# A change to a kernel

A Trainium2 kernel in raw Bass. Each change is traced through the code before it is run; then its result is given, and at the end why.

## The inputs

From the reference program:

~~~python
D_MODEL = 1024
BATCH = 1
SEQ = 512
DEPTH = 1
RET_HEADS = 4
RET_DK = 64
RET_DV = 128
RET_CHUNK = 128
DSA_HEADS = 8
DSA_KV_HEADS = 2
DSA_HD = 64
IDX_HEADS = 8
IDX_HD = 64
TOPK_MAX = 256
Q_BLOCK = 128
N_EXPERTS = 32
TOP_K = 4
D_EXPERT = D_MODEL
SWIGLU_LIMIT = 7.0
SWIGLU_ALPHA = 1.702
MOE_BLOCK = 128
EPS = 1e-6
RET_W = RET_HEADS * RET_DV
DSA_W = DSA_HEADS * DSA_HD
MIX_W = RET_W + DSA_W
IN_SPLITS = (RET_HEADS * RET_DK,
             RET_HEADS * RET_DK,
             RET_W,
             RET_W,
             DSA_HEADS * DSA_HD,
             DSA_KV_HEADS * DSA_HD,
             DSA_KV_HEADS * DSA_HD,
             IDX_HEADS * IDX_HD,
             IDX_HD,
             IDX_HEADS)
IN_COLS = sum(IN_SPLITS)
kernel_name = 'hybrid_retention_dsa_moe_layer'
_drawn_inputs = setup_inputs
def setup_inputs(seed: int = 0) -> dict:
    key = jax.random.key(seed)
    ks = jax.random.split(key, 16)
    f32 = jnp.float32
    def nrm(k, shape, scale):
        return jax.random.normal(k, shape, f32) * scale
    return {
        'x': nrm(ks[0], (BATCH, SEQ, D_MODEL), 1.0),
        'c': nrm(ks[1], (BATCH, D_MODEL), 1.0),
        'ada_w': nrm(ks[2], (DEPTH, D_MODEL, 6 * D_MODEL), 0.5 * D_MODEL ** -0.5),
        'ada_b': nrm(ks[3], (DEPTH, 6 * D_MODEL), 0.02),
        'norm1_g': 1.0 + nrm(ks[4], (DEPTH, D_MODEL), 0.02),
        'w_in': nrm(ks[5], (DEPTH, D_MODEL, IN_COLS), D_MODEL ** -0.5),
        'mix_scale': 1.0 + nrm(ks[6], (DEPTH, MIX_W), 0.02),
        'w_o': nrm(ks[7], (DEPTH, MIX_W, D_MODEL), MIX_W ** -0.5),
        'norm2_g': 1.0 + nrm(ks[8], (DEPTH, D_MODEL), 0.02),
        'router_w': nrm(ks[9], (DEPTH, D_MODEL, N_EXPERTS), D_MODEL ** -0.5),
        'router_b': nrm(ks[10], (DEPTH, N_EXPERTS), 0.01),
        'w_gu': nrm(ks[11], (DEPTH, N_EXPERTS, D_MODEL, 2 * D_EXPERT), D_MODEL ** -0.5),
        'b_gu': nrm(ks[12], (DEPTH, N_EXPERTS, 2 * D_EXPERT), 0.01),
        'w_down': nrm(ks[13], (DEPTH, N_EXPERTS, D_EXPERT, D_MODEL), D_EXPERT ** -0.5),
        'b_down': nrm(ks[14], (DEPTH, N_EXPERTS, D_MODEL), 0.01),
        'final_g': 1.0 + nrm(ks[15], (D_MODEL,), 0.02),
    }
def setup_inputs(seed=0):
    import zlib
    import numpy as np
    out = dict(_drawn_inputs(seed))
    spreads = {}
    factors = {'norm1_g': 3.105,
     'mix_scale': 6.937,
     'norm2_g': 11.527,
     'router_b': 21.462,
     'b_gu': 43.538,
     'b_down': 180.167,
     'final_g': 22.802}
    for name, (base, spread) in spreads.items():
        noise = np.random.default_rng([zlib.crc32(name.encode()), seed]).standard_normal(out[name].shape)
        drawn = base * np.exp(spread * noise) if base else spread * noise
        out[name] = __import__('jax').numpy.asarray(drawn.astype(out[name].dtype))
    for name, factor in factors.items():
        out[name] = (out[name] * factor).astype(out[name].dtype)
    return out
~~~

## The kernel

This version passes the check below. Parts that the changes do not touch are left out, as marked.

~~~python
import math
from contextlib import ExitStack
import numpy as np
import concourse.bass as bass
from concourse import mybir
ALU = mybir.AluOpType
ACT = mybir.ActivationFunctionType
AX = mybir.AxisListType
F32 = mybir.dt.float32
F32R = mybir.dt.float32r
BF16 = mybir.dt.bfloat16
I32 = mybir.dt.int32
U32 = mybir.dt.uint32
P = 128
D = 1024
S = 512
T = S // P
# ... lines 18 to 23 left out
E = 32
K = 4
# ... lines 26 to 37 left out
SLOT = 2048
SLOTS = 6
# ... lines 40 to 42 left out
GU, DN = 8, 4
CHUNKS = GU + DN
PARTS = 4
HALF = SLOT // 2
AHEAD = 4
# ... lines 48 to 75 left out
SUM_BANKS = [2, 4, 6, 0]
TURN_LAG, VALUE_LAG = 2, 3
OUT_UNITS = [(t, n, two) for t in range(T) for n in range(4) for two in range(2)]
# ... lines 79 to 85 stand in the diff
LOAD_RANK = [ORDER[:p].count("H") if m == "H" else N_WIDE + ORDER[:p].count("L") for p, m in enumerate(ORDER)]
def wide(i):
    return i >= E or ORDER[i] == "H"
def chunk_wide(n):
    i, c = divmod(n + DN, CHUNKS)
    if n < GU:
        return wide(0)
    return wide(i) if i < E and c < GU else wide(i - 1)
MAIN_CHUNKS = CHUNKS * E
SPLIT_CHUNKS = [n for n in range(MAIN_CHUNKS) if chunk_wide(n)]
RAW_CHUNKS = MAIN_CHUNKS - len(SPLIT_CHUNKS)
def splits_before(n):
    if isinstance(n, int) and n < MAIN_CHUNKS:
        return sum(m < n for m in SPLIT_CHUNKS)
    return n - RAW_CHUNKS
def wides_before(i):
    return ORDER[:i].count("H") if isinstance(i, int) and i <= E else i - N_NARROW
def narrows_before(i):
    return ORDER[:i].count("L")
SPLIT_EVERY = 3
H_DVE = 5
def build(nc, x, c, ada_w, ada_b, norm1_g, w_in, mix_scale, w_o, norm2_g, router_w, router_b,
# ... lines 108 to 116 left out
    b_rows_dram = nc.dram_tensor("b_rows_parts", (4, E, 256), F32, kind="Internal").ap()
    gate_dram = nc.dram_tensor("gate_rows", (S * K, 1), F32, kind="Internal").ap()
    ctx = ExitStack()
    with ctx:
        def sb(name, shape, dt=F32):
            return ctx.enter_context(nc.sbuf_tensor(name, shape, dt))
        def sem(name):
            return ctx.enter_context(nc.semaphore(name))
        banks = ctx.enter_context(nc.psum_tensor("bank", [P, 4096], F32))
        bank = [banks[:, 512 * i:512 * i + 512] for i in range(8)]
        ring = sb("ring", [P, SLOTS * SLOT])
        xs = sb("xs", [P, T, D])
# ... lines 129 to 131 left out
        def view(at, *dims):
            n = int(np.prod(dims))
            assert at + n <= AREA, (at, dims)
            v = area[:, at:at + n]
            if len(dims) == 2:
                v = v.rearrange("p (a b) -> p a b", a=dims[0])
            if len(dims) == 3:
                v = v.rearrange("p (a b c) -> p a b c", a=dims[0], b=dims[1])
            return v
# ... lines 141 to 167 left out
        g_row = view(17408, D)
        tmp = view(7168, 512)
        xn2 = view(0, T, D)
# ... lines 171 to 176 left out
        zeros = view(8256, S // 2).bitcast(BF16)
        xg = view(16384, D)
        xgT = view(4608, KD, P)
# ... lines 180 to 186 stand in the diff
        beyond = view(15888, NARROW)
        sg = view(13312, D)
        act = view(17408, D)
        g2_row = view(9216, D)
# ... lines 191 to 197 stand in the diff
        dist = sb("dist", [P, S])
        future = sb("future", [P, S])
        iota_p = dist[:, 0:P]
        after = dist[:, P:2 * P]
# ... lines 202 to 234 left out
        sidx = sb("sidx", [P, 1], U32)
# ... lines 236 to 238 left out
        prT = nc.alloc_sbuf_tensor_at("prT", [P, 6, T, P], F32, offset=-(-nc.sbuf_base // 32) * 32)
        e_hi = sb("e_hi", [P, PARTS, SLOT], F32R)
        tail_at = area_at + (nc.sbuf_base - area_at) % 512
        e_lo_at = [nc.sbuf_base, nc.sbuf_base + 4 * SLOT, tail_at, tail_at + 4 * SLOT]
        e_lo = [nc.alloc_sbuf_tensor_at(f"e_lo{n}", [P, SLOT], F32R, offset=at) for n, at in enumerate(e_lo_at)]
        act_hi = nc.alloc_sbuf_tensor_at("act_hi", [P, KD, P], F32R, offset=tail_at + 4 * 5632)
        act_lo = nc.alloc_sbuf_tensor_at("act_lo", [P, KD, P], F32R, offset=tail_at + 4 * 6656)
        with ExitStack() as first:
            h_lo = first.enter_context(nc.sbuf_tensor("h_lo", [P, KD, S], F32R))
            h_hi = first.enter_context(nc.sbuf_tensor("h_hi", [P, KD, S], F32R))
            beyond_h = -(-nc.sbuf_base // 32) * 32
        ring_more = sb("ring_more", [P, 2 * SLOT])
        b_raw = ring_more[:, 0:512]
        b_part = ring_more[:, 768:768 + 3 * 256].bitcast(BF16).rearrange("p (j n) -> p j n", j=3)
        with ExitStack() as second:
            hT = second.enter_context(nc.sbuf_tensor("hT", [P, KD, S], F32))
# ... lines 255 to 267 stand in the diff
        gate_rows = routes[:, 640:768]
        hotC = routes[:, 512:640].rearrange("p (n e) -> p n e", e=E)
        hot32 = routes[:, 1024:1152].rearrange("p (t e) -> p t e", e=E)
        gate, gate_last = future[:, 65:66], future[:, 67:68]
# ... lines 272 to 275 left out
        dst_i, tok_i = routes[:, 1632:1680].bitcast(I32), routes[:, 1680:1736].bitcast(I32)
# ... lines 277 to 281 left out
        hi_ready, lo_ready, chunk_used = sem("hi_ready"), sem("lo_ready"), sem("chunk_used")
        bias_used, upper_moved, order_consts = sem("bias_used"), sem("upper_moved"), sem("order_consts")
# ... lines 284 to 321 left out
        tables_ready, bias_in, bias_stored = sem("tables_ready"), sem("bias_in"), sem("bias_stored")
        gidx_ready, gathered = sem("gidx_ready"), sem("gathered")
# ... lines 324 to 330 stand in the diff
        xt_full, xt_taken, at_full = sem("xt_full"), sem("xt_taken"), sem("at_full")
        ahi_ready, alo_ready = sem("ahi_ready"), sem("alo_ready")
        up_ready, glu_ready, act_ready, y_ready = sem("up_ready"), sem("glu_ready"), sem("act_ready"), sem("y_ready")
        all_scattered = sem("all_scattered")
        last_rows_in = sem("last_rows_in")
        y_in = [sem(f"y_in{t}") for t in range(T)]
        gates_ready, gates_stored, gate_in = sem("gates_ready"), sem("gates_stored"), sem("gate_in")
        sum_stored, aidx_ready = sem("sum_stored"), sem("aidx_ready")
        last_root, out_ready, out_done = sem("last_root"), sem("out_ready"), sem("out_done")
        def of_head(sums, h):
            return sums[:].rearrange("p (n h) -> p h n", h=RH)[:, h, :]
        def slot(n):
            s = n % SLOTS
            return ring[:, s * SLOT:(s + 1) * SLOT]
# ... lines 345 to 375 left out
        class Opening:
            def __init__(self, i):
                self.i, self.n0 = i, CHUNKS * i
            def at(self, c):
                return self.n0 + c
# ... lines 381 to 385 left out
        class Later:
            def __init__(self, i):
                self.i = i
            def at(self, c):
                return self.i * CHUNKS + (c - DN)
            def raw_slot(self, c):
                return c % SLOTS
            def landed(self, c):
                s = c % SLOTS
                return raw_in[s], self.i * 32 + 16 * (c // SLOTS + (1 if s >= 4 else 0))
        def rows_of(t):
            rows = ring[:, t * K * D:(t + 1) * K * D] if t < T - 1 else ring_more[:]
# ... lines 398 to 403 stand in the diff
            if isinstance(i, int) and i < E:
                return g_rows_in[i % 2], 64 * (i // 2 + 1)
# ... lines 406 to 408 left out
        def _(sp):
# ... lines 410 to 414 left out
            for t in range(T):
                sp.dma_start(xs[:, t, :], x[t * P:(t + 1) * P, :]).then_inc(x_in[t], 16)
# ... lines 417 to 468 left out
            def raw_free(period, c):
                before = period.at(c) - SLOTS
                if isinstance(before, int) and before < MAIN_CHUNKS and not chunk_wide(before):
                    sp.wait_ge(chunk_used, before + 1)
                else:
                    sp.wait_ge(lo_ready, splits_before(before) + 1)
# ... lines 475 to 501 left out
            def gate_up_chunks(i, e):
                period = Later(i)
                for c in range(GU):
                    raw_free(period, c)
                    gu_chunk(period, c, e)
                    if c == 4 and not isinstance(i, int):
                        up_bias(i, e)
            def down_chunks(i, e_before):
                period = Later(i)
                for q in range(DN):
                    raw_free(period, GU + q)
                    down_chunk(period, GU + q, q, e_before)
            def closing(i, e_before):
                period = Later(i)
                for q in range(DN):
                    raw_free(period, q)
                    down_chunk(period, q, q, e_before)
            sp.wait_ge(act_taken, A_RV + 2 * T)
            for g in range(4):
# ... lines 521 to 526 stand in the diff
                if i == 1:
                    sp.wait_ge(tables_ready, 1)
                if i + 1 < E:
                    e_next = sp.value_load(expert_at[0:1, i + 1:i + 2], min_val=0, max_val=E - 1)
# ... lines 531 to 539 stand in the diff
                opening(E, e_first)
                with sp.Fori(E + 1, ITEMS) as i:
                    e = sp.value_load(over_i[0:1, bass.ds(i - E, 1)], min_val=0, max_val=E - 1)
                    e_before = sp.value_load(over_i[0:1, bass.ds(i - (E + 1), 1)], min_val=0, max_val=E - 1)
                    gate_up_chunks(i, e)
                    down_chunks(i, e_before)
# ... lines 546 to 554 stand in the diff
            for n in range(2 * T):
                t, cols = n // 2, half_cols(n)
                sp.wait_ge(out_ready, n + 1)
                sp.dma_start(out[t * P:(t + 1) * P, cols], xs[:, t, cols]).then_inc(out_done, 16)
            sp.wait_ge(out_done, 16 * 2 * T)
        @block.gpsimd
        def _(pool):
            steps = [0]
            def done(ins):
                steps[0] += 1
                ins.then_inc(pool_step, 1)
                pool.wait_ge(pool_step, steps[0])
# ... lines 567 to 569 left out
            done(nc.gpsimd.affine_select(out=ident[:], in_=ones[:], compare_op=ALU.is_equal, fill=0.0, base=0,
# ... lines 571 to 639 left out
            pool.dma_start(g2_row, g_dram[1].partition_broadcast(P)).then_inc(last_rows_in, 16)
            pool.dma_start(fg_row, final_g.partition_broadcast(P)).then_inc(last_rows_in, 16)
            for t in range(T):
# ... lines 643 to 645 left out
                pool.dma_start(sum_dram[t * P:(t + 1) * P, :], xs[:, t, :]).then_inc(sum_stored, 16)
# ... lines 647 to 656 left out
            for g in range(4):
                rows = slice(32 * g, 32 * g + 32)
                nc.gpsimd.tensor_tensor(b_down_cols[rows, :], b_down_cols[rows, :], g2_row[rows, 256 * g:256 * g + 256],
                                        ALU.mult).then_inc(b_down_ready, 1)
                pool.wait_ge(b_down_ready, g + 1)
            pool.dma_start(b_rows_dram.rearrange("g e n -> (g e) n"), b_down_cols).then_inc(b_rows_stored, 16)
            def take_rows(nxt):
                pool.tensor_copy(gidx[:].bitcast(I32), tok_i[:, nxt]).then_inc(gidx_ready, 1)
# ... lines 665 to 668 left out
            take_rows(slice(1, 2))
# ... lines 670 to 673 left out
            def load_gates(before, into):
                pool.tensor_copy(sidx[:].bitcast(I32), dst_i[:, before]).then_inc(sidx_ready, 1)
                pool.wait_ge(sidx_ready, 1)
                pool.indirect_dma_start(out=into, out_offset=None, in_=gate_dram,
# ... lines 678 to 715 stand in the diff
            pool.wait_ge(gates_stored, 16)
            pool.wait_ge(sum_stored, 16 * T)
            steady(1)
            with pool.Fori(2, E - 1) as i:
                steady(i)
            n_over = pool.value_load(over_i[0:1, 16:17], min_val=0, max_val=OVER)
# ... lines 722 to 736 stand in the diff
        def _(a):
            steps = [0]
            def done(ins):
                steps[0] += 1
                ins.then_inc(act_step, 1)
                a.wait_ge(act_step, steps[0])
            def copy(dst, src, scale=1.0):
                return nc.scalar.activation(dst, src, ACT.Copy, scale=scale)
# ... lines 745 to 748 left out
            for t in range(T):
                a.wait_ge(x_in[t], 16)
                done(nc.scalar.activation(xn[:, t, :], xs[:, t, :], ACT.Square, accum_out=ss[:, t:t + 1]))
            a.wait_ge(consts_ready, 1)
            copy(nmax[:, 0, 0:1], ident[:, 0:1]).then_inc(y_ready, 1)
            nc.scalar.activation(rt[:, 0:T], ss[:, 0:T], ACT.Sqrt, scale=1.0 / D, bias=epsc[:]).then_inc(rms_root, 1)
            a.wait_ge(rms_inv, 1)
            for t in range(T):
                copy(xn[:, t, :], xs[:, t, :], ri[:, t:t + 1]).then_inc(xn_ready, 1)
            j = A_VEC
            a.wait_ge(act_full, j + 1)
            copy(vecT[:], abank(j)[:, 0:72]).then_inc(act_taken, 1)
            def w_hi_part(h):
# ... lines 762 to 768 left out
                copy(split_half(w_hi, h), w_half(h)).then_inc(w_hi_ready, 1)
            w_hi_part(0)
            a.wait_ge(affine_ready, 1)
            for k in range(KD):
# ... lines 773 to 778 left out
                else:
                    affine(h_whole[k], hbank(k)[:], a1[:, k:k + 1], modA[:, k:k + 1]).then_inc(act_taken, 1)
                    a.wait_ge(act_taken, j + 1)
                    copy(h_hi[:, k, :], h_whole[k]).then_inc(h_hi_ready, 1)
            for h in range(3, AHEAD):
                w_hi_part(h)
            def take(j, dst, scale=1.0, src=None):
                a.wait_ge(act_full, j + 1)
                copy(dst, abank(j)[:] if src is None else src, scale).then_inc(act_taken, 1)
            a.wait_ge(act_full, A_IK + 1)
            copy(ikT[0:HD, :], abank(A_IK)[0:HD, :]).then_inc(key_copied, 1)
            copy(iwT, abank(A_IK)[HD:KEY_COLS, :]).then_inc(act_taken, 1)
# ... lines 791 to 819 left out
            def rows_out_of_bank(half):
                a.wait_ge(rest_used, KD * (half + 1))
                copy(mrow[:, half, :], bank[7][:]).then_inc(mrow_ready, 1)
# ... lines 823 to 846 left out
            for h in range(RH):
# ... lines 848 to 852 left out
                copy(ro[:, :, h, :], b[:].rearrange("p (t e) -> p t e", t=T)).then_inc(ro_taken, 1)
# ... lines 854 to 872 left out
            def normal(t):
# ... lines 874 to 878 left out
                copy(xn2[:, t, :], xs[:, t, :], ri[:, t:t + 1]).then_inc(xn2_ready, 1)
# ... lines 880 to 895 left out
            def hi(period, c):
                n = period.at(c)
                a.wait_ge(*period.landed(c))
                if not isinstance(n, int) or n >= MAIN_CHUNKS:
                    a.wait_ge(chunk_used, n - (PARTS - 1))
                elif splits_before(n) >= PARTS:
                    a.wait_ge(chunk_used, SPLIT_CHUNKS[splits_before(n) - PARTS] + 1)
                copy(e_hi[:, c % PARTS, :], raw(period.raw_slot(c))).then_inc(hi_ready, 1)
# ... lines 904 to 913 left out
            def x_parts(i):
                for half in range(2):
# ... lines 916 to 921 left out
                    if isinstance(i, int) and not wide(i):
                        continue
                    a.wait_ge(xt_taken, i * 2 + (half + 1))
                    copy(x_hi[:, 4 * half:4 * half + 4, :], xgT[:, 4 * half:4 * half + 4, :]).then_inc(xhi_ready, 1)
            def act_parts(i):
                for half in range(2):
                    a.wait_ge(at_full, i * 2 + (half - 1))
                    if isinstance(i, int) and not wide(i - 1):
                        copy(actT[:, 2 * half:2 * half + 2, :],
                             bank[6 + half][:, 0:256].rearrange("p (k n) -> p k n", k=2)).then_inc(ahi_ready, 1)
                        continue
                    copy(act_hi[:, 4 * half:4 * half + 4, :],
                         bank[6 + half].rearrange("p (k n) -> p k n", k=4)).then_inc(ahi_ready, 1)
            def glu(i, full):
                a.wait_ge(chunk_used, full)
# ... lines 937 to 943 stand in the diff
                period, after = Opening(0), Later(1)
                for c in range(PARTS, GU):
# ... lines 946 to 956 left out
                a.wait_ge(chunk_used, period.at(GU))
                copy(x_hi[:, 0:4, :], xgT[:, 0:4, :]).then_inc(xhi_ready, 1)
                glu(0, period.at(GU))
                copy(x_hi[:, 4:8, :], xgT[:, 4:8, :]).then_inc(xhi_ready, 1)
                hi(after, 2)
                hi(after, 3)
            def opening(i):
                period, after = Opening(i), Later(i + 1)
# ... lines 965 to 970 left out
            def steady(i):
                period, after = Later(i), Later(i + 1)
                act_parts(i)
                for c in range(PARTS, CHUNKS):
                    hi(period, c)
                glu(i, period.at(GU))
                x_parts(i + 1)
                for c in range(PARTS):
                    hi(after, c)
            def mixed(i):
# ... lines 981 to 985 left out
                early = GU if not wide(i - 1) else CHUNKS if wide(i) else GU + 2
# ... lines 987 to 994 left out
                if i + 1 < E and wide(i + 1):
                    for c in range(PARTS):
                        hi(after, c)
                if i + 1 == E:
                    for half in range(2):
                        a.wait_ge(at_full, 2 * E + (half - 1))
                        copy(last_actT[:, 2 * half:2 * half + 2, :],
# ... lines 1002 to 1013 left out
            for i in range(1, E):
                mixed(i)
# ... lines 1016 to 1023 stand in the diff
                    hi(Opening(E), c)
                opening(E)
                with a.Fori(E + 1, ITEMS) as i:
                    steady(i)
                closing(ITEMS)
            nc.scalar.activation(nmax[:, 0, 0:1], epsc[:], ACT.Sqrt)
            for t in range(T):
                a.wait_ge(rows_added, t + 1)
                done(nc.scalar.activation(rows_of(t)[:, 1, :], xs[:, t, :], ACT.Square, accum_out=ss[:, t:t + 1]))
                nc.scalar.activation(rt[:, t:t + 1], ss[:, t:t + 1], ACT.Sqrt, scale=1.0 / D,
                                     bias=epsc[:]).then_inc(last_root, 1)
        @block.tensor
        def _(pe):
# ... lines 1037 to 1154 left out
            def by_token(o, h, t):
                pair, rows = slice(h % AHEAD, h % AHEAD + 2), slice(t * P, (t + 1) * P)
# ... lines 1157 to 1421 left out
            def gate_up(period):
# ... lines 1423 to 1432 left out
                for b in range(4):
                    rows = slice(32 * b, 32 * b + 3)
                    mm = pe.matmul(bank[b][:], ones_b[rows, :], bias_g[rows, :], start=True, stop=False)
                mm.then_inc(bias_used, 1)
                for c in range(GU):
# ... lines 1438 to 1451 left out
                    mm.then_inc(chunk_used, 1)
                    if i is 0:
                        beside_first(c)
                    if i is 1 and c == 0:
                        pe.wait_ge(act_ready, 1)
                        act_turn(1, 0)
                        act_turn(1, 1)
            def gate_up_narrow(period):
# ... lines 1460 to 1465 left out
                for g in range(4):
                    rows, half = slice(32 * g, 32 * g + 3), slice(NARROW * (g % 2), NARROW * (g % 2) + NARROW)
# ... lines 1468 to 1470 left out
                for c in range(GU):
                    pe.wait_ge(*period.landed(c))
                    w = raw(period.raw_slot(c))
                    for g in range(4):
                        half = slice(NARROW * (g % 2), NARROW * (g % 2) + NARROW)
                        mm = pe.matmul(bank[g // 2][half, :], xgT[:, c, 0:NARROW], w[:, 512 * g:512 * g + 512],
                                       start=False, stop=(c == GU - 1))
                    mm.then_inc(chunk_used, 1)
            def down_narrow(period, c0, out, turned, between=None):
                i = period.i
                pe.wait_ge(y_ready, i)
                pe.wait_ge(ahi_ready, i * 2)
                for n in range(DN):
                    pe.wait_ge(*period.landed(c0 + n))
                    w = raw(period.raw_slot(c0 + n))
                    for k in range(2):
                        left = turned[:, 2 * (n % 2) + k, NARROW * (n // 2):NARROW * (n // 2) + NARROW]
                        for q in range(2):
                            mm = pe.matmul(out[NARROW * q:NARROW * q + NARROW, :], left,
# ... lines 1490 to 1497 stand in the diff
                    down_narrow(period, c0, bank[4], actT, between)
                    return
                pe.wait_ge(y_ready, i)
                pe.wait_ge(alo_ready, wides_before(i) * 2)
                for n in range(DN):
                    c = c0 + n
                    pe.wait_ge(hi_ready, splits_before(period.at(c)) + 1)
                    for k in range(2):
                        kk = 2 * n + k
                        for q in range(2):
                            cols = slice(k * D + q * 512, k * D + q * 512 + 512)
# ... lines 1509 to 1512 left out
                    for k in range(2):
                        kk = 2 * n + k
                        for q in range(2):
                            cols = slice(k * D + q * 512, k * D + q * 512 + 512)
# ... lines 1517 to 1524 stand in the diff
            def opening(i):
                gate_up(Opening(i))
# ... lines 1527 to 1534 left out
            def turned_taken(i, half):
                if isinstance(i, int) and not wide(i - 1):
# ... lines 1537 to 1539 left out
            def steady(i):
                period = Later(i)
                if i is not 1:
                    pe.wait_ge(act_ready, i)
                    act_turn(i, 0)
                    act_turn(i, 1)
                if isinstance(i, int) and not wide(i):
                    gate_up_narrow(period)
                else:
                    gate_up(period)
                pe.wait_ge(gathered, i * 16 + 16)
                for half in range(2):
# ... lines 1552 to 1558 stand in the diff
                    turn_narrow(half)
            def last_steady():
                period = Later(E - 1)
                pe.wait_ge(act_ready, E - 1)
# ... lines 1563 to 1565 left out
                down(period, GU, last_act_turn)
            def closing(i):
                pe.wait_ge(act_ready, i)
                act_turn(i, 0)
                act_turn(i, 1)
                down(Later(i), 0)
# ... lines 1572 to 1574 left out
            pe.wait_ge(tables_ready, 1)
            steady(1)
            for i in range(2, E - 1):
# ... lines 1578 to 1587 stand in the diff
                pe.wait_ge(y_ready, E + 1)
                opening(E)
                with pe.Fori(E + 1, ITEMS) as i:
# ... lines 1591 to 1617 stand in the diff
            def done(ins):
                steps[0] += 1
                ins.then_inc(dve_step, 1)
                v.wait_ge(dve_step, steps[0])
            tt, ts, stt = nc.vector.tensor_tensor, nc.vector.tensor_scalar, nc.vector.scalar_tensor_tensor
            v.wait_ge(csig_ready, 1)
            tt(sc_c[:], cs[:], csig[:], ALU.mult).then_inc(silu_ready, 1)
# ... lines 1625 to 1637 left out
            stt(out=a1[:], in0=modA[:, 8:16], scalar=1.0, in1=vecT[:, 48:56], op0=ALU.add,
                op1=ALU.mult).then_inc(affine_ready, 1)
# ... lines 1640 to 1654 left out
            for n in range(3 * IH):
# ... lines 1656 to 1659 left out
                stt(out=o, in0=rel[:, n % 3, 0:w], scalar=iw[:, t, h:h + 1],
                    in1=future[:, S - w:S] if h == 0 else o, op0=ALU.mult, op1=ALU.add).then_inc(rel_added, 1)
# ... lines 1662 to 1697 left out
            for t in range(T):
                v.wait_ge(rgsig_ready, t + 1)
                tt(rgs[:, t, :], dbank(D_RG + t)[:], rsig[:, t, :], ALU.mult).then_inc(dve_taken, 1)
# ... lines 1701 to 1707 left out
            for h in range(RH):
# ... lines 1709 to 1712 left out
                for m in range(T):
                    j = D_RS + h * T + m
                    v.wait_ge(dve_full, j + 1)
                    tt(rs[:, h % 2, RS_AT[m]:RS_AT[m] + RS_W[m]], dbank(j)[:, 0:RS_W[m]],
                       decay[:, h, 0:RS_W[m]], ALU.mult).then_inc(dve_taken, 1)
# ... lines 1718 to 1729 left out
            def normalised(i):
# ... lines 1731 to 1734 left out
                for b in range(2):
                    p = pr[:, i % 4, b, 0:w]
                    ts(p, p, pinv[:, i % 4, b:b + 1], None, ALU.mult).then_inc(norm_ready, 1)
            def residual(t, q):
# ... lines 1739 to 1741 left out
                tt(tmp, dbank(j)[:], g_row[:, q * 512:(q + 1) * 512], ALU.mult).then_inc(dve_taken, 1)
# ... lines 1743 to 1748 left out
            def normed_head(h):
                v.wait_ge(ro_summed, h + 1)
                done(nc.vector.reciprocal(of_head(ri, h), of_head(rt, h)))
                for n in range(T):
                    r = n * RH + h
                    o = rgs[:, n, h * P:(h + 1) * P]
                    stt(out=o, in0=ro[:, n, h, :], scalar=ri[:, r:r + 1], in1=o,
                        op0=ALU.mult, op1=ALU.mult).then_inc(ret_ready, 1)
            def mix_columns(t, first, b, taken):
                tt(hT[:, first:first + 4, t * P:(t + 1) * P], b.rearrange("p (k n) -> p k n", n=P),
                   vecT[:, 64 + first:68 + first].unsqueeze(2).broadcast_to((P, 4, P)), ALU.mult).then_inc(taken, 1)
# ... lines 1760 to 1768 left out
            stt(out=a2[:], in0=modB[:, 8:16], scalar=1.0, in1=vecT[:, 56:64], op0=ALU.add,
                op1=ALU.mult).then_inc(affine_ready, 1)
# ... lines 1771 to 1811 left out
            def place(t):
# ... lines 1813 to 1815 left out
                tt(hotC, hot[:, c4, :], dbank(j)[:, 0:E].unsqueeze(1).broadcast_to((P, K, E)),
                   ALU.mult).then_inc(dve_taken, 1)
# ... lines 1818 to 1836 left out
            def first_places(t):
                done(nc.vector.tensor_copy(first_rank[:, t:t + 1], dbank(D_[f"c{t}"])[:, 0:1]))
                ts(first_slots[:, t, :], iota_p, first_rank[:, t:t + 1], hot32[:, t, 0:1], ALU.is_equal,
                   ALU.mult).then_inc(first_ready, 1)
# ... lines 1841 to 1907 left out
            ts(sel16[:], iota_p[:, 0:16], pos[:, 0:1], flag[:, 0:1], ALU.is_equal, ALU.mult).then_inc(table_in, 1)
# ... lines 1909 to 1912 left out
            tt(gates[:], gates[:], ri[:, 0:T].unsqueeze(2).broadcast_to((P, T, K)), ALU.mult).then_inc(gates_ready, 1)
# ... lines 1914 to 1918 left out
            done(tt(dstf[:, 2:E], bank[4][:, 66:64 + E], keep_rows[:, 2:E], ALU.mult))
            lists(2, 48).then_inc(tables_ready, 1)
            lo(Later(1), 1)
            v.wait_ge(last_rows_in, 32)
            def clip(i, full):
                v.wait_ge(chunk_used, full)
                w = 512 if isinstance(i, int) and not wide(i) else 1024
                ts(uc[:, 0:w], banks[:, w:2 * w], LIMIT + 1.0, 1.0 - LIMIT, ALU.min, ALU.max).then_inc(up_ready, 1)
            def swiglu(i):
                v.wait_ge(up_ready, i + 1)
                v.wait_ge(glu_ready, i + 1)
                w = 512 if isinstance(i, int) and not wide(i) else 1024
                stt(out=act[:, 0:w], in0=sg[:, 0:w], scalar=GLU_TOP, in1=uc[:, 0:w], op0=ALU.min,
                    op1=ALU.mult).then_inc(act_ready, 1)
            def narrow_rows(rows, sums, moved, scale, count):
                n = slice(0, NARROW)
                stt(out=rows[n, 0:512], in0=sums[n, :], scalar=scale[n, :], in1=g2_row[n, 0:512], op0=ALU.mult,
                    op1=ALU.mult)
# ... lines 1937 to 1952 stand in the diff
                stt(out=ys, in0=banks[:, 2048:3072], scalar=gate, in1=g2_row, op0=ALU.mult,
                    op1=ALU.mult).then_inc(y_ready, 1)
            def first_opening():
                after = Later(1)
                clip(0, GU)
# ... lines 1958 to 1962 left out
            def opening(i):
                period, after = Opening(i), Later(i + 1)
                for c in range(PARTS, GU):
                    lo(period, c)
                clip(i, period.at(GU))
# ... lines 1968 to 1971 left out
            def steady(i):
                period, after = Later(i), Later(i + 1)
                lo(period, 4)
                lo(period, 5)
                act_rest(i)
                for c in range(6, CHUNKS - 1):
                    lo(period, c)
                clip(i, period.at(GU))
                lo(period, CHUNKS - 1)
                swiglu(i)
                x_rest(i + 1)
                for c in range(PARTS):
                    lo(after, c)
                rows_out(i, i * CHUNKS + 8)
            def mixed(i):
                period, after = Later(i), Later(i + 1)
                if wide(i):
                    lo(period, 4)
                    lo(period, 5)
                if wide(i - 1):
                    act_rest(i)
                chunks = [c for c in range(6, CHUNKS) if (wide(i) if c < GU else wide(i - 1))]
                held = [c for c in chunks if c >= (CHUNKS - 1 if wide(i) else GU + 2)]
# ... lines 1995 to 1997 left out
                clip(i, period.at(GU))
                if wide(i):
# ... lines 2000 to 2002 left out
                if not wide(i):
                    for c in held:
                        lo(period, c)
                if i + 1 < E and wide(i + 1):
# ... lines 2007 to 2013 stand in the diff
                        ALU.mult))
                for t in range(T):
# ... lines 2016 to 2027 stand in the diff
                v.wait_ge(y_ready, i + 1)
            first_opening()
# ... lines 2030 to 2040 stand in the diff
                opening(E)
# ... lines 2042 to 2049 stand in the diff
                for n in (2 * t, 2 * t + 1):
                    o = xs[:, t, half_cols(n)]
                    stt(out=o, in0=o, scalar=ri[:, t:t + 1], in1=fg_row[:, half_cols(n)], op0=ALU.mult,
                        op1=ALU.mult).then_inc(out_ready, 1)
            def add_rows_of(t):
                v.wait_ge(y_in[t], 16)
                v.wait_ge(sum_full, t + 1)
                at = 512 * SUM_BANKS[t]
                tt(xs[:, t, :], xs[:, t, :], banks[:, at:at + 1024], ALU.add).then_inc(rows_added, 1)
# ... lines 2059 to 2067 left out
_OUTS = [((1, S, D), "float32")]
# ... lines 2069 to 2083 left out
~~~

## The check

Each version is built for the chip and then run in the instruction-level simulator with its race detector on. The run must end, and the outputs must be finite and agree with the reference within bounds. A version can fail by a data race, a semaphore race, a deadlock, NaN or inf, wrong values, a read of memory that it has not written, or a refusal by the build. The simulator fills memory that was never written with NaN and refuses most reads of bytes that still belong to an earlier tile. The race detector takes semaphore waits and drains, with what follows from them, as order. Queue order serves between TensorE's matmuls and transposes, except in the row-tile case below; on another engine it does not order a compute instruction's write after an earlier compute instruction's read, whatever the distance. It also counts as data races, when nothing orders them, two engines on one PSUM bank and 32-partition quadrant, reads included; two matmuls from different row tiles of one tiling mode into one bank and quadrant; and two Pool instructions in which different Q7 cores both read or both write the same 16 partitions, the cores being counted from each operand's start partition. A wait on an engine's compute instruction covers its earlier compute instructions. Most reads of SBUF or PSUM bytes last written under another tensor's name are refused, padding included.

## Change 1, to the kernel above

~~~diff
--- before.py
+++ after.py
@@ -79,7 +79,7 @@
 BESIDE = [1 if 4 <= i < STEPS else 2 if i >= STEPS else 0 for i in range(STEPS + VALUE_LAG)]
 ORDER = "HH" + "LHLHLHHLHLHLHHLHLHLHHLHLHHLHLL"
 NARROW = 64
-assert len(ORDER) == E and ORDER[:2] == "HH" and ORDER[-1] == "L"
+assert len(ORDER) == E and ORDER[:2] == "HH" and ORDER[-2:] == "LL"
 N_WIDE = ORDER.count("H")
 N_NARROW = E - N_WIDE
 assert (N_WIDE - 1) * (CAP + 1) > S * K
@@ -180,7 +180,7 @@
         uc = view(11264, D)
         ys = view(12288, D)
         upper = view(15360, 512)
-        last_upper = view(13824, 512)
+        g2_halves = upper
         actT = view(5632, 4, P)
         load, ahead, chosen = view(15264, E), view(15296, E), view(15328, E)
         is_narrow, my_rank, my_load = view(15880, 1), view(15881, 1), view(15882, 1)
@@ -191,7 +191,8 @@
         fg_row = view(10240, D)
         bias_pair = [view(at, 256).bitcast(BF16) for at in (14336, 15952)]
         b_down_cols = view(14592, 256)
-        one_hot, ys_last = view(17408, T, P), uc
+        one_hots = [view(11264, T, P), view(7696, T, P)]
+        tail_rows = [view(11776, 512), view(8208, 512)]
         ones_b = view(15104, P // 2).bitcast(BF16)
         ident = sb("ident", [P, P])
         ones = sb("ones", [P, P])
@@ -255,13 +256,13 @@
             ro = hT[:, 0:4, :].rearrange("p t (h e) -> p t h e", h=RH)
         last_actT = nc.alloc_sbuf_tensor_at("last_actT", [P, 4, P], F32, offset=-(-nc.sbuf_base // 32) * 32)
         x_hi = sb("x_hi", [P, KD, P], F32R)
+        b_rows = nc.alloc_sbuf_tensor_at("b_rows", [P, D], F32, offset=-(-nc.sbuf_base // 32) * 32)
         x_lo = sb("x_lo", [P, KD, P], F32R)
         routes = sb("routes", [P, 1736])
         expert_at = sb("expert_at", [1, E], I32)
         tie, load_rank, keep_rows = [nc.alloc_sbuf_tensor_at(name, [P, E], F32, offset=beyond_h + 4 * E * n)[:]
                                      for n, name in enumerate(("tie", "load_rank", "keep_rows"))]
         gate_t = routes[:, 0:128]
-        b_rows = ring[:, 4 * SLOT:4 * SLOT + D]
         last_token_of = routes[:, 768:773]
         hot = routes[:, 0:512].rearrange("p (n e) -> p n e", e=E)
         gate_of = routes[:, 640:768].rearrange("p (t e) -> p t e", e=E)
@@ -324,7 +325,7 @@
         sidx_ready, scattered = sem("sidx_ready"), sem("scattered")
         g_rows_in = [sem("g_rows_in0"), sem("g_rows_in1")]
         b_rows_stored, b_rows_in = sem("b_rows_stored"), sem("b_rows_in")
-        one_hot_cleared = sem("one_hot_cleared")
+        tail_kept, tail_restored = sem("tail_kept"), sem("tail_restored")
         b_down_in, b_down_ready, gate_of_ready = sem("b_down_in"), sem("b_down_ready"), sem("gate_of_ready")
         rows_left, gate_t_full, gate_t_ready = sem("rows_left"), sem("gate_t_full"), sem("gate_t_ready")
         sum_full, rows_added = sem("sum_full"), sem("rows_added")
@@ -398,6 +399,8 @@
             return rows.rearrange("p (k d) -> p k d", k=K)
         def half_cols(n):
             return slice((n % 2) * 512, (n % 2) * 512 + 512)
+        def scattered_by(i):
+            return i - 1 if isinstance(i, int) and i <= E else i - 3
         def bias_of(i):
             return bias_pair[i % 2 if isinstance(i, int) and i < E else 0]
         def bias_landed(i):
@@ -521,6 +524,10 @@
                 rows = slice(32 * g, 32 * g + 32)
                 sp.dma_start(b_raw[rows, 0:512], b_gu[:, 512 * g:512 * g + 512]).then_inc(bias_in, 16)
             opening(0, 0)
+            def load_b_rows():
+                for t in range(T):
+                    sp.dma_start(b_rows[32 * t:32 * t + 32, :].rearrange("e (g n) -> e g n", g=4),
+                                 b_rows_dram.rearrange("g e n -> e g n")).then_inc(b_rows_in, 16)
             e_before, e = 0, 1
             for i in range(1, E):
                 gate_up_chunks(i, e)
@@ -531,9 +538,11 @@
                     up_bias(i + 1, e_next)
                 down_chunks(i, e_before)
                 e_before, e = e, e_next
+                if i == E - 2:
+                    sp.wait_ge(chunk_used, Later(ORDER.rindex("H")).at(GU))
+                    sp.wait_ge(b_rows_stored, 16)
+                    load_b_rows()
             closing(E, e_before)
-            raw_free(Later(E), DN)
-            sp.wait_ge(b_rows_stored, 16)
             n_over = sp.value_load(over_i[0:1, 16:17], min_val=0, max_val=OVER)
             with sp.If(n_over > 0):
                 e_first = sp.value_load(over_i[0:1, 0:1], min_val=0, max_val=E - 1)
@@ -546,9 +555,8 @@
                 e_last = sp.value_load(over_i[0:1, OVER - 1:OVER], min_val=0, max_val=E - 1)
                 closing(ITEMS, e_last)
                 sp.wait_ge(lo_ready, splits_before(Later(ITEMS).at(0)))
-            for t in range(T):
-                sp.dma_start(b_rows[32 * t:32 * t + 32, :].rearrange("e (g n) -> e g n", g=4),
-                             b_rows_dram.rearrange("g e n -> e g n")).then_inc(b_rows_in, 16)
+                load_b_rows()
+                sp.wait_ge(tail_restored, 1)
             sp.wait_ge(all_scattered, 1)
             for t in range(T):
                 sp.dma_start(xs[:, t, :], sum_dram[t * P:(t + 1) * P, :]).then_inc(y_in[t], 16)
@@ -678,38 +686,35 @@
                                         in_offset=bass.IndirectOffsetOnAxis(ap=sidx[:, 0:1], axis=0),
                                         bounds_check=last_row, oob_is_err=False).then_inc(gate_in, 16)
                 pool.sem_clear(sidx_ready)
-            def add_rows(i, before, rows, early=False):
-                if not early:
-                    pool.wait_ge(y_ready, i + 1)
+            def add_rows(i, before, rows, tail):
+                pool.wait_ge(y_ready, i + 1)
                 if i is not 1:
-                    pool.wait_ge(scattered, (i - 1) * 16)
+                    pool.wait_ge(scattered, (i - 1 - tail) * 16)
                 pool.tensor_copy(aidx.bitcast(I32), tok_i[:, before]).then_inc(aidx_ready, 1)
-                if early:
-                    pool.wait_ge(y_ready, i + 1)
                 pool.wait_ge(aidx_ready, 1)
                 pool.indirect_dma_start(out=sum_dram,
                                         out_offset=bass.IndirectOffsetOnAxis(ap=aidx[:, 0:1], axis=0),
                                         in_=rows, in_offset=None, bounds_check=last_token, oob_is_err=False,
                                         compute_op=ALU.add).then_inc(scattered, 16)
                 pool.sem_clear(aidx_ready)
-            def store(i, before):
+            def store(i, before, tail):
                 load_gates(before, gate)
-                add_rows(i, before, ys)
+                add_rows(i, before, ys, tail)
             def opening(i):
                 if i == 0:
                     pool.wait_ge(tables_ready, 1)
                 bring(i, slice(i + 2, i + 3))
-            def steady(i):
+            def steady(i, tail=0):
                 if i is 1:
                     bring(1, slice(3, 4))
-                    store(1, slice(0, 1))
+                    store(1, slice(0, 1), 0)
                     return
                 after, before = pool.snap(i + 2), pool.snap(i - 1)
                 bring(i, bass.ds(after, 1))
-                store(i, bass.ds(before, 1))
+                store(i, bass.ds(before, 1), tail)
             def closing(i):
-                store(i, slice(i - 1, i))
-                pool.wait_ge(scattered, i * 16)
+                store(i, slice(i - 1, i), 2)
+                pool.wait_ge(scattered, (i - 2) * 16)
             opening(0)
             pool.wait_ge(gates_ready, 1)
             pool.dma_start(gate_dram.rearrange("(t p k) o -> p t (k o)", t=T, k=K), gates[:]).then_inc(gates_stored, 16)
@@ -722,15 +727,12 @@
             load_gates(slice(E - 2, E - 1), gate)
             pool.wait_ge(gate_in, (E - 1) * 16)
             load_gates(slice(E - 1, E), gate_last)
-            add_rows(E - 1, slice(E - 2, E - 1), ys, early=True)
-            pool.wait_ge(scattered, (E - 1) * 16)
+            pool.wait_ge(scattered, (E - 2) * 16)
             with pool.If(n_over > 0):
-                add_rows(E, slice(E - 1, E), ys_last)
-                pool.wait_ge(scattered, E * 16)
                 bring(E - 1, slice(E + 1, E + 2))
                 opening(E)
                 with pool.Fori(E + 1, ITEMS) as i:
-                    steady(i)
+                    steady(i, 2)
                 closing(ITEMS)
             nc.gpsimd.memset(sidx[:], 0).then_inc(all_scattered, 1)
         @block.scalar
@@ -937,7 +939,7 @@
                 w = 512 if isinstance(i, int) and not wide(i) else 1024
                 nc.scalar.activation(sg[:, 0:w], banks[:, 0:w], ACT.Gelu_apprx_sigmoid).then_inc(glu_ready, 1)
             def upper_rows(i):
-                if not wide(i - 1):
+                if not wide(i - 1) and i < E - 1:
                     a.wait_ge(chunk_used, Later(i).at(CHUNKS))
                     copy(upper[0:NARROW, :], bank[4][NARROW:P, :]).then_inc(upper_moved, 1)
             def first_opening():
@@ -1016,8 +1018,6 @@
             n_over = a.value_load(over_i[0:1, 16:17], min_val=0, max_val=OVER)
             a.wait_ge(gate_t_full, 1)
             copy(gate_t, bank[6][:, 0:P]).then_inc(gate_t_ready, 1)
-            a.wait_ge(chunk_used, MAIN_CHUNKS)
-            copy(last_upper[0:NARROW, :], bank[0][NARROW:P, :]).then_inc(upper_moved, 1)
             with a.If(n_over > 0):
                 x_parts(E)
                 for c in range(PARTS):
@@ -1490,8 +1490,8 @@
                                            w[:, k * D + q * 512:k * D + q * 512 + 512],
                                            start=(n == 0 and k == 0), stop=(n == DN - 1 and k == 1))
                     mm.then_inc(chunk_used, 1)
-                    if between is not None and n == 2:
-                        between()
+                    if between is not None:
+                        between(n)
             def down(period, c0, between=None):
                 i = period.i
                 if isinstance(i, int) and not wide(i - 1):
@@ -1517,8 +1517,8 @@
                             lo = e_lo[c % PARTS][:, cols]
                             mm = pe.matmul(bank[4 + q][:], act_hi[:, kk, :], lo, start=False, stop=(kk == KD - 1))
                     mm.then_inc(chunk_used, 1)
-                    if between is not None and n == 2:
-                        between()
+                    if between is not None:
+                        between(n)
             def gate_turn():
                 pe.wait_ge(gate_of_ready, 1)
                 pe.transpose(bank[6][:, 0:P], gate_rows, ident[:]).then_inc(gate_t_full, 1)
@@ -1552,7 +1552,9 @@
                     turned_taken(i, half)
                     x_turn(i + 1, half)
                 down(period, GU)
-            def last_act_turn():
+            def last_act_turn(n):
+                if n != 2:
+                    return
                 pe.wait_ge(act_ready, E)
                 for half in range(2):
                     turned_taken(E - 1, half)
@@ -1578,10 +1580,35 @@
                 steady(i)
             n_over = pe.value_load(over_i[0:1, 16:17], min_val=0, max_val=OVER)
             last_steady()
-            down_narrow(Later(E), 0, bank[0], last_actT, gate_turn)
+            def bias_sum(t, half):
+                rows = slice(32 * t, 32 * t + 32)
+                return pe.matmul(bank[SUM_BANKS[t] + half][:], gate_t[rows, :],
+                                 b_rows[rows, half * 512:half * 512 + 512], start=True, stop=False)
+            def tail_sum(item, t):
+                for half in range(2):
+                    rows = slice(NARROW * half, NARROW * half + NARROW)
+                    mm = pe.matmul(bank[SUM_BANKS[t] + half][:], one_hots[item][rows, t, :], tail_rows[item][rows, :],
+                                   start=False, stop=(item == 1))
+                return mm
+            def first_sums(t):
+                bias_sum(t, 0)
+                bias_sum(t, 1)
+                tail_sum(0, t)
+            def beside_last(n):
+                if n == 0:
+                    gate_turn()
+                if n == 1:
+                    pe.wait_ge(gate_t_ready, 1)
+                    pe.wait_ge(b_rows_in, 64)
+                    pe.wait_ge(y_ready, E)
+                    first_sums(0)
+                if n == 2:
+                    first_sums(1)
+            down_narrow(Later(E), 0, bank[0], last_actT, beside_last)
+            first_sums(2)
             with pe.If(n_over > 0):
+                pe.wait_ge(tail_kept, 1)
                 pe.wait_ge(gathered, E * 16)
-                pe.wait_ge(gate_t_ready, 1)
                 for half in range(2):
                     pe.wait_ge(ahi_ready, 2 * E)
                     x_turn(E, half)
@@ -1591,27 +1618,15 @@
                     steady(i)
                 closing(ITEMS)
                 pe.wait_ge(y_ready, ITEMS + 1)
-            pe.wait_ge(gate_t_ready, 1)
-            pe.wait_ge(b_rows_in, 64)
-            pe.wait_ge(y_ready, E)
-            def bias_sum(t, half):
-                rows = slice(32 * t, 32 * t + 32)
-                return pe.matmul(bank[SUM_BANKS[t] + half][:], gate_t[rows, :],
-                                 b_rows[rows, half * 512:half * 512 + 512], start=True, stop=False)
-            for half in range(2):
+                pe.wait_ge(b_rows_in, 128)
+                pe.wait_ge(tail_restored, 1)
                 for t in range(T - 1):
-                    bias_sum(t, half)
+                    first_sums(t)
             pe.wait_ge(rows_left, 1)
-            def last_rows(t):
-                for half in range(2):
-                    mm = pe.matmul(bank[SUM_BANKS[t] + half][:], one_hot[:, t, :],
-                                   ys_last[:, half * 512:half * 512 + 512], start=False, stop=True)
-                mm.then_inc(sum_full, 1)
-            for t in range(T - 1):
-                last_rows(t)
-            bias_sum(T - 1, 0)
-            bias_sum(T - 1, 1)
-            last_rows(T - 1)
+            for t in range(T):
+                if t == T - 1:
+                    first_sums(t)
+                tail_sum(1, t).then_inc(sum_full, 1)
         @block.vector
         def _(v):
             steps = [0]
@@ -1937,16 +1952,11 @@
                 v.wait_ge(upper_moved, count)
                 stt(out=rows[n, 512:1024], in0=moved[n, :], scalar=scale[n, :], in1=g2_row[n, 512:1024], op0=ALU.mult,
                     op1=ALU.mult).then_inc(y_ready, 1)
-            def last_rows_out():
-                v.wait_ge(chunk_used, E * CHUNKS)
-                v.wait_ge(gate_in, E * 16)
-                narrow_rows(ys_last, bank[0], last_upper, gate_last, N_NARROW)
-                v.wait_ge(y_ready, E + 1)
             def rows_out(i, full):
                 v.wait_ge(chunk_used, full)
                 v.wait_ge(gate_in, i * 16)
                 if i is not 1:
-                    v.wait_ge(scattered, (i - 1) * 16)
+                    v.wait_ge(scattered, scattered_by(i) * 16)
                 if isinstance(i, int) and not wide(i - 1):
                     narrow_rows(ys, bank[4], upper, gate, narrows_before(i))
                     return
@@ -2007,7 +2017,8 @@
                     x_rest(i + 1)
                     for c in range(PARTS):
                         lo(after, c)
-                rows_out(i, period.at(CHUNKS))
+                if i + 1 < E:
+                    rows_out(i, period.at(CHUNKS))
             def gate_sums():
                 v.wait_ge(gates_ready, 1)
                 done(tt(hot, hot, gates.rearrange("p t k -> p (t k)").unsqueeze(2).broadcast_to((P, T * K, E)),
@@ -2016,12 +2027,21 @@
                     o = nc.vector.tensor_reduce(gate_of[:, t, :],
                                                 hot[:, t * K:(t + 1) * K, :].rearrange("p k e -> p e k"), AX.X, ALU.add)
                 o.then_inc(gate_of_ready, 1)
-            def last_one_hot():
-                done(nc.vector.tensor_copy(last_token_of[:, 4:5], tok_i[:, E - 1:E]))
+            def tail_places(item, p):
+                for half in range(2):
+                    rows = slice(NARROW * half, NARROW * half + NARROW)
+                    done(nc.vector.tensor_copy(last_token_of[rows, 4:5], tok_i[0:NARROW, p:p + 1]))
                 for t in range(T):
                     done(ts(last_token_of[:, t:t + 1], last_token_of[:, 4:5], -float(P * t), None, ALU.add))
                 for t in range(T):
-                    ts(one_hot[:, t, :], iota_p, last_token_of[:, t:t + 1], None, ALU.is_equal)
+                    done(ts(one_hots[item][:, t, :], iota_p, last_token_of[:, t:t + 1], None, ALU.is_equal))
+            def tail_gate(i, column):
+                v.wait_ge(gate_in, i * 16)
+                done(nc.vector.tensor_copy(column[NARROW:P, :], column[0:NARROW, :]))
+            def tail_out(item, i, sums, column):
+                v.wait_ge(chunk_used, Later(i).at(CHUNKS) if i < E else MAIN_CHUNKS)
+                stt(out=tail_rows[item], in0=sums, scalar=column, in1=g2_halves, op0=ALU.mult,
+                    op1=ALU.mult).then_inc(y_ready, 1)
             def closing(i):
                 act_rest(i)
                 rows_out(i, i * CHUNKS)
@@ -2030,11 +2050,21 @@
             for i in range(1, E):
                 mixed(i)
             n_over = v.value_load(over_i[0:1, 16:17], min_val=0, max_val=OVER)
+            v.wait_ge(act_ready, E)
+            for half in range(2):
+                rows = slice(NARROW * half, NARROW * half + NARROW)
+                done(nc.vector.tensor_copy(g2_halves[rows, :], g2_row[rows, 512 * half:512 * half + 512]))
+            tail_places(0, E - 2)
+            tail_gate(E - 1, gate)
+            tail_out(0, E - 1, bank[4][:], gate)
             gate_sums()
-            last_one_hot()
-            last_rows_out()
+            tail_places(1, E - 1)
+            tail_gate(E, gate_last)
+            tail_out(1, E, bank[0][:], gate_last)
+            v.wait_ge(y_ready, E + 1)
             with v.If(n_over > 0):
-                v.wait_ge(scattered, E * 16)
+                v.wait_ge(sum_stored, 16 * T)
+                nc.vector.tensor_copy(xs[:, 0, :], uc).then_inc(tail_kept, 1)
                 x_rest(E)
                 for c in range(PARTS):
                     lo(Opening(E), c)
@@ -2042,8 +2072,8 @@
                 with v.Fori(E + 1, ITEMS) as i:
                     steady(i)
                 closing(ITEMS)
-                nc.vector.memset(one_hot, 0.0).then_inc(one_hot_cleared, 1)
-                v.wait_ge(one_hot_cleared, 1)
+                nc.vector.tensor_copy(uc, xs[:, 0, :]).then_inc(tail_restored, 1)
+                v.wait_ge(tail_restored, 1)
             def final(t):
                 v.wait_ge(last_root, t + 1)
                 done(nc.vector.reciprocal(ri[:, t:t + 1], rt[:, t:t + 1]))
~~~

### Trace

1. Hunks in order.
 - `ORDER[-2:] == "LL"`: the last two positions must be narrow.
 - `last_upper` goes. `g2_halves` becomes the name for `upper`, area columns 15360..15872.
 - `one_hots` at 11264 and 7696, `tail_rows` at 11776 and 8208, replacing `one_hot`, `ys_last`.
 - `b_rows` moves out of the ring to the address where `x_lo` begins.
 - Semaphores `tail_kept`, `tail_restored` replace `one_hot_cleared`; helper `scattered_by`.
 - SP: `load_b_rows` at i == 30 behind `chunk_used` and `b_rows_stored`; again in the overflow branch.
 - Pool: the scatter of position 30 is removed; `scattered` targets drop by one or two items.
 - ScalarE: `upper_rows` skips i = 31; the `last_upper` copy goes.
 - TensorE: `between(n)`; `first_sums` and `tail_sum` into `SUM_BANKS`.
 - VectorE: `rows_out(31)` is replaced by `tail_places`, `tail_gate`, `tail_out`, with save and restore of `uc`.

2. ORDER. The 30-character part ends `...HLL`, so positions 29, 30, 31 are H, L, L. The assert holds, and `ORDER.rindex("H")` is 29.

3. Does `b_rows` overwrite live `x_lo`? `b_rows` is [P, 1024] fp32, 4096 bytes, like `x_lo` [P, 8, 128]. SP waits `chunk_used` >= `Later(29).at(8)` = 29*12 + 4 = 352, which covers chunks 0..351, including all of item 29's gate_up. Items 30 and 31 are narrow and use `xgT` directly, so `x_lo` has no later reader on the main path. The count is reachable: SP has loaded up to `Later(30).at(11)` = 367 and its `raw_free` already demands progress near chunk 361. `b_rows_stored` comes from the Pool's DMA issued ahead of its main loop. Four DMAs of 32 partitions fill all 128 rows and 4*256 columns; 4*16 = 64 matches `pe.wait_ge(b_rows_in, 64)`. The bytes PE reads were therefore last written under the name `b_rows`.

4. Semaphore counts. `y_ready` starts at 1 from ScalarE; `rows_out(1..30)` brings it to 31; `tail_out(0)` makes 32 = E, `tail_out(1)` 33. TensorE's `down_narrow(Later(E), ...)` waits `y_ready` >= 32. `tail_out(0)` needs `chunk_used` >= `Later(31).at(12)` = 380, all earlier on PE, `act_ready` = 32 from VectorE's own `swiglu(31)`, and `gate_in` >= 31*16. Pool's loads number 30 in stores 1..30, then a 31st into `gate` and a 32nd into `gate_last`. No cycle there.

5. Does `gate_turn` at n == 0 stall for ever? It waits `gate_of_ready` from `gate_sums`, which follows `tail_out(0)` on VectorE and does not need chunk 381. ScalarE then copies `gate_t` and raises `gate_t_ready`; its removed wait on MAIN_CHUNKS would have stood after that copy anyway. At n == 1 TensorE's waits are `gate_t_ready`, `b_rows_in`, `y_ready`: all reachable. `tail_out(1)` waits 384, which PE reaches without `rows_left`.

6. `scattered`. Pool now adds rows for i = 1..30, positions 0..29: 30 scatters, and `(E - 2) * 16` = 480 fits. Positions 30 and 31 arrive by `tail_sum`, so no expert is lost or counted twice. `rows_out(30)` waits 29*16; `add_rows(30)` with tail 0 waits 29*16.

7. Layout of the values. `bank[4]` after a narrow down holds columns 0..511 in partitions 0..63 and 512..1023 in partitions 64..127 (`out[NARROW * q:...]`). `g2_halves` is filled alike, `column[64:128]` copies `column[0:64]`, and `last_token_of[64:128]` copies `tok_i[0:64]`. `tail_sum` half 1 multiplies rows 64..127 into bank+1, the upper columns. The product is right. Rows past the list have a token outside the range, which the former scatter also relied on through `bounds_check`; they meet zeros in the one-hot.

8. Are the new area bytes free? `one_hots[0]` and `tail_rows[0]` are exactly `uc`, 11264..12288, last read by `swiglu(31)`; VectorE waits `act_ready` >= 32. `upper` was last read at i = 29 (position 28 narrow; 29 is wide and i = 31 skips), also behind that wait, and its ScalarE copy was awaited through `upper_moved`. `ys`, still read by the scatter of i = 30, starts at 12288: no overlap. `one_hots[1]` and `tail_rows[1]` take 7696..8720, below `g2_row` at 9216. `act_lo` ends at 7680 plus a shift from `tail_at` of less than 128 columns; if that shift passed 16 columns it would touch `one_hots[1]`, but PE's last main-path read of `act_lo` is for item 29, before the awaited chunk 380. Only the overflow branch could matter, and the lines fixing the shift are left out.

9. Same-engine hazards on VectorE: each write in `tail_places` and `tail_gate` goes through `done`. The two `last_token_of` passes are thus ordered, write after read included. `tail_out(0)` reads `g2_halves` after `done`.

10. PSUM banks. `first_sums(0)` writes 2 and 3, last used by wide item 29; narrow gate_up touches only 0 and 1. `first_sums(1)` writes 4 and 5: bank 4's reader is `tail_out(0)`, ordered by `y_ready` 32, and ScalarE's copy out of bank 4 is skipped at i = 31. `first_sums(2)` writes 6 and 7: bank 6's `gate_t` copy is covered by `gate_t_ready`, the turned activations by `ahi_ready` 64. Banks 0 and 1 wait for `rows_left`, whose increment is left out; the old `last_rows` leaned on it for the same VectorE product and bank.

11. Row tiles. Could two row tiles of one mode meet in a bank? Bank `SUM_BANKS[t]` gets one 32-row `bias_sum` at 32t and 64-row products always from rows 0..63; bank+1 always from rows 64..127. Within the 64-row mode each bank sees one tile. Accumulation runs start=True, then adds, with `stop` on item 1. The Trainium skill's PSUM page says a first matmul clears its bank's bits; the interleaved `down_narrow` group is in bank 0, so it is untouched.

12. `between` callers: `last_act_turn(n)` returns unless n == 2, `beside_last(n)` uses 0, 1, 2; all take an argument. `tail_sum` returns `mm`, so `sum_full` counts 1..4.

13. Overflow branch. PE waits `tail_kept`; `uc` goes to `xs[:, 0, :]` after `sum_stored`, returns through `tail_restored`, and SP reloads `xs` only after that. `b_rows` is reloaded and 128 awaited. `x_rest(E)` overwrites `x_lo` after PE's `x_turn(E)`, behind the first sums. `scattered_by(33)` = 30 matches.

14. Weighing: no fault was found on the main path. The riskiest new access is the DMA of `b_rows` over `x_lo`, closed by `sp.wait_ge(chunk_used, Later(ORDER.rindex("H")).at(GU))`. What remains is the unseen increment of `rows_left` and the unseen shift of `act_lo`. The forecast is a pass.

Verdict before the run: it passes the check (chance of passing: 82 in 100).

### Result

The version failed with a data race.

~~~text
RaceCondition: Single-core race (core 0)
WRITE(sidx) without proper synchronization with prior op READ(sidx) that updates gate_in to 512, but this WRITE only waited on gate_in >= 496.
Prior Instruction I-3931 :  PL DMACopy wait:S[sidx_ready]>=1 out=[dt.float32@future_set+67:[[512, 128], [1, 1]]] in=[dt.float32@gate_rows_set:[[1, 2048], [1, 1]], dt.uint32@sidx_set:[[1, 128], [1, 1]], R[Pool_val_2047_3813]] queue=qPoolDynamic mode=Copy oob_is_err=False cce_op=AluOpType.bypass single_packet=False ant_dge_precooked=False  update:S[gate_in]+=16
Current Instruction I-4015 :  PL Memset out=[dt.uint32@sidx_set:[[1, 128], [1, 1]]] mode=Const constant=0  update:S[all_scattered]++1
~~~

## Trying a fix

The Pool's memset of `sidx`, which raises `all_scattered`, is a write after a read by the gather of `load_gates(slice(E - 1, E), gate_last)`. That 32nd gather completes at `gate_in` 512; the memset's only `gate_in` wait, 31*16 = 496, stands before the gather and covers the 31st. The change removed `add_rows(E - 1, ..., early=True)` with its wait for `(E - 1) * 16`. That scatter was issued after the gather, so its completion likely gave the order. The kept target, `(E - 2) * 16` = 480, counts only scatters issued before it. VectorE's wait for 512 does not order the Pool. A repair can make the Pool wait for 512. Before the `If` it also stands ahead of the overflow's first `load_gates`, which rewrites `sidx` without the removed `add_rows(E, ...)`.

~~~diff
--- before.py
+++ after.py
@@ -728,4 +728,5 @@
             pool.wait_ge(gate_in, (E - 1) * 16)
             load_gates(slice(E - 1, E), gate_last)
+            pool.wait_ge(gate_in, E * 16)
             pool.wait_ge(scattered, (E - 2) * 16)
             with pool.If(n_over > 0):
~~~

The Pool waits for the full 512 after issuing the last gather, so both later writers of `sidx` follow its read. The count is reachable: 30 gathers in the stores and two after them give 32*16, and none waits for the memset. Overflow gathers come later, so their increments are ordered after the wait. No space is added. What remains is a second fault that this one hid, in the new tail sums or around the unseen increment of `rows_left`; that leaves a pass likely. Chance of passing: 82 in 100.

The patched version passed the check.

The pass confirms that waiting for the full count of the last gather closes the reported race; the wait's place before the `If` was not tested alone, and the patched version was not run on a chip. The wait cures the fault and keeps the change. It gives up the overlap of that gather with the Pool's work that follows. Whether the overflow's first `load_gates` lacked an order rests on `bring`, whose body is left out.

## Why change 1 failed

By the stated check, queue order on Pool does not order a compute instruction's write after an earlier DMA's read, and a wait on completions issued before the read says nothing of it. What protected the indices before was likely the completion of the deleted scatter, issued after the gather; no run tests this.

On a chip, indices zeroed before a late read would fetch wrong gates; whether that happens there is not shown.

The trace in hindsight. No step visited `sidx`. Step 6 dealt with the removed scatter only as a sum over experts and a matter of counts, finding that "`(E - 2) * 16` = 480 fits". It never asked what the deleted `pool.wait_ge(scattered, (E - 1) * 16)` had also protected.

Step 4 counted the gather as "a 32nd into `gate_last`" but named no wait for its completion. The printed Pool lines showed the gap: the first closing `load_gates` is followed by a `gate_in` wait before `sidx` is rewritten, the second by none before the memset. The patched version adds that wait.

Step 14 named the wrong riskiest access; `b_rows` over `x_lo` was not what the check reported. Its list of what remains was also too short, since it left out the last gather's read of `sidx`. The recounted numbers of steps 3, 4 and 6 (352, 367, 361, 380, 480, 32) hold.

To carry over. When a change deletes a DMA or a wait, or lowers a completion target, list every buffer that earlier DMAs on that engine still read, index columns included, and find the wait that now covers each before its next write.
